# A change to a kernel

A Trainium2 kernel in Tile for eight cores. Each change is traced through the code before it is run; then its result is given, and at the end why.

## The inputs

From the reference program:

~~~python
D_MODEL = 1024
BATCH = 1
SEQ = 512
DEPTH = 2
N_A_LAYERS = DEPTH // 2
N_B_LAYERS = DEPTH - N_A_LAYERS
HEAD_DIM = 64
MIX_WIDTH = D_MODEL
MEM_HEADS = 4
MEM_WIDTH = MEM_HEADS * HEAD_DIM
MAIN_WIDTH = MIX_WIDTH - MEM_WIDTH
CHUNK = 128
A_GROUPS = 6
A_GROUP_DIM = MAIN_WIDTH // A_GROUPS
FOX_HEADS = MAIN_WIDTH // HEAD_DIM
Q_BLOCK = 128
N_MEM = 256
D_FF = -(-8 * D_MODEL // (3 * 256)) * 256
RMS_EPS = 1e-6
LN_EPS = 1e-5
FORGET_BIAS = 4.0
kernel_name = "yoco_gmlp_fox_memory_hybrid"
_drawn_inputs = setup_float32
def setup_float32(seed: int = 0) -> dict:
    key = jax.random.key(0)
    ks = jax.random.split(key, 24)
    f32 = jnp.float32
    def dense(k, shape, fan_in):
        return jax.random.normal(k, shape, f32) * (fan_in ** -0.5)
    def gain(k, shape):
        return 1.0 + 0.05 * jax.random.normal(k, shape, f32)
    x = jax.random.normal(ks[0], (BATCH, SEQ, D_MODEL), f32)
    mem = jax.random.normal(ks[1], (BATCH, N_MEM, D_MODEL), f32)
    w_shared_kv = jnp.concatenate([
        dense(ks[19], (D_MODEL, 2 * MAIN_WIDTH), D_MODEL),
        0.1 * dense(ks[20], (D_MODEL, FOX_HEADS), D_MODEL)], axis=-1)
    return {
        'x': x,
        'mem': mem,
        'ln_mix_pre': gain(ks[2], (DEPTH, D_MODEL)),
        'ln_mix_post': gain(ks[3], (DEPTH, D_MODEL)),
        'ln_ffn_pre': gain(ks[4], (DEPTH, D_MODEL)),
        'ln_ffn_post': gain(ks[5], (DEPTH, D_MODEL)),
        'ln_mem': gain(ks[6], (DEPTH, D_MODEL)),
        'w_mem_kv': dense(ks[7], (DEPTH, D_MODEL, 2 * MEM_WIDTH), D_MODEL),
        'w_out': dense(ks[8], (DEPTH, MIX_WIDTH, D_MODEL), MIX_WIDTH),
        'w_ffn_gate': dense(ks[9], (DEPTH, D_MODEL, D_FF), D_MODEL),
        'w_ffn_up': dense(ks[10], (DEPTH, D_MODEL, D_FF), D_MODEL),
        'w_ffn_down': dense(ks[11], (DEPTH, D_FF, D_MODEL), D_FF),
        'w_in_a': dense(ks[12], (N_A_LAYERS, D_MODEL, 2 * MAIN_WIDTH + MEM_WIDTH), D_MODEL),
        'w_spatial': dense(ks[13], (N_A_LAYERS, A_GROUPS, CHUNK, CHUNK), CHUNK),
        'b_spatial': 1.0 + 0.05 * jax.random.normal(ks[14], (N_A_LAYERS, A_GROUPS, CHUNK), f32),
        'ln_v_g': gain(ks[15], (N_A_LAYERS, MAIN_WIDTH)),
        'ln_v_b': 0.02 * jax.random.normal(ks[16], (N_A_LAYERS, MAIN_WIDTH), f32),
        'ln_shared': gain(ks[17], (D_MODEL,)),
        'w_shared_kv': w_shared_kv,
        'b_forget': FORGET_BIAS + 0.1 * jax.random.normal(ks[18], (FOX_HEADS,), f32),
        'w_in_b': dense(ks[21], (N_B_LAYERS, D_MODEL, MAIN_WIDTH + MEM_WIDTH), D_MODEL),
    }
def setup_float32(seed=0):
    import zlib
    import numpy as np
    out = dict(_drawn_inputs(seed))
    spreads = {}
    factors = {'ln_mem': 5.18,
     'ln_v_b': 5.969,
     'b_forget': 28.472,
     'b_spatial': 2.788,
     'ln_v_g': 4.021,
     'ln_shared': 8.0}
    for name, (base, spread) in spreads.items():
        noise = np.random.default_rng([zlib.crc32(name.encode()), seed]).standard_normal(out[name].shape)
        drawn = base * np.exp(spread * noise) if base else spread * noise
        out[name] = jnp.asarray(drawn.astype(out[name].dtype))
    for name, factor in factors.items():
        out[name] = (out[name] * factor).astype(out[name].dtype)
    return out
def setup_inputs():
    return {k: jnp.asarray(v).astype(jnp.bfloat16) for k, v in setup_float32(0).items()}
~~~

## The kernel

This version passes the check below. Parts that the changes do not touch are left out, as marked.

~~~python
import functools
import numpy as np
import concourse.bass as bass
from concourse import mybir
from concourse.libnrt import PhysicalAddress, get_dma_mask_from_physical, logical_to_physical_core_id
BF = mybir.dt.bfloat16
F32 = mybir.dt.float32
A = mybir.AluOpType
AF = mybir.ActivationFunctionType
AX = mybir.AxisListType
NODE = 128
NEG = -1.0e30
def input_shard_spec():
    q = ("core_b", "hbm")
    return {
        "w_ffn_gate": (None, None, q),
        "w_ffn_up": (None, None, q),
        "w_ffn_down": (None, q, None),
    }
@functools.cache
def phys_table(node4):
    return [logical_to_physical_core_id(lg, node4, trn_type="TRN2") for lg in range(NODE)]
@functools.cache
def reach(a, b):
    return get_dma_mask_from_physical(a, b)
def bf16(a):
    import ml_dtypes
    return np.asarray(a, dtype=np.float32).astype(ml_dtypes.bfloat16)
def const_arrays():
    ident = np.eye(128, dtype=np.float32)
    triu = np.triu(np.ones((128, 128), np.float32))
    sel = np.zeros((128, 3, 128), np.float32)
    for h in range(3):
        for b in range(3):
            sel[32 * b + h, h, :] = 1.0
    c = np.concatenate([ident, triu, sel.reshape(128, 384)], axis=1)
    m = np.zeros((2, 128, 768), np.float32)
    p = np.arange(128)[:, None]
    for g in range(2):
        k = np.arange(256)[None, :]
        m[g, :, 0:256] = np.where(k <= g * 128 + p, 0.0, NEG)
        k = np.arange(512)[None, :]
        m[g, :, 256:768] = np.where(k <= (3 - g) * 128 + p, 0.0, NEG)
    return bf16(c), bf16(m)
def kernel(tc, ins, outs):
    nc = tc.nc
    out = outs[0]
# ... lines 48 to 53 left out
    with (
        tc.sbuf_pool(name="w", bufs=1) as W,
        tc.sbuf_pool(name="wk", bufs=2) as S,
        tc.psum_pool(name="pa", bufs=4) as PA,
        tc.psum_pool(name="py", bufs=2) as PY,
        tc.psum_pool(name="ps", bufs=1) as PS,
        tc.psum_pool(name="pz", bufs=1) as PZ,
    ):
        def wt(shape, dt, name):
            return W.tile(shape, dt, name=name)
        def st(shape, dt, name):
            n = int(np.prod(shape[1:])) * (4 if dt == F32 else 2)
            for size, bufs in ((512, 4), (768, 6), (1024, 7), (1536, 5), (2048, 3)):
                if size // 2 < n <= size and n >= 300:
                    big = S.tile([128, size // 4], F32, name=name, tag="c%d" % size, bufs=bufs)
                    v = big[0:shape[0], 0:(n + 3) // 4]
                    if dt != F32:
                        v = v.bitcast(dt)
                    if len(shape) == 3:
                        v = v.rearrange("p (a b) -> p a b", a=shape[1])
                    return v
            return S.tile(shape, dt, name=name, tag=name)
        def pa(shape, dt, name):
            return PA.tile(shape, dt, name=name, tag="a")
        xt = [wt([128, 1024], BF, f"x{i}") for i in range(2)]
        xo = [wt([32, 1024], BF, f"xo{i}") for i in range(2)]
        cons = wt([128, 640], BF, "cons")
        ident = cons[:, 0:128]
        triu = cons[:, 128:256]
        mask = wt([128, 768], BF, "mask")
        wv0 = wt([128, 8, 256], BF, "wv0")
# ... lines 85 to 94 left out
        wd = [wt([128, 6, 1024], BF, f"wd{l}") for l in range(2)]
        wkf = wt([128, 8, 195], BF, "wkf")
        wv1 = wv0
        wq1 = wuq
        bfg = wt([67, 1], BF, "bfg")
        kp = lambda ap: ap.rearrange("(k p) c -> p k c", p=128)
        sp = nc.sync
        rowx = [g * 128, (3 - g) * 128]
        X = ins["x"][0]
        act = nc.scalar
        gains = [("ln_mix_pre", 0), ("ln_mem", 1), ("ln_mix_post", 2), ("ln_ffn_pre", 3), ("ln_ffn_post", 4)]
        def load_gain(eng, n, i):
            eng.dma_start(out=gstk[16 * i:16 * i + 16, :], in_=ins[n].rearrange("l (k p) -> (l k) p", p=128))
        act.dma_start(out=cons[:, 0:256], in_=cdram[:, 0:256])
        load_gain(act, *gains[0])
        load_gain(act, *gains[1])
# ... lines 111 to 114 left out
        def load_wmk(l):
            for v in range(2):
                sp.dma_start(out=wmk[l][:, :, 64 * v:64 * v + 64],
                             in_=kp(ins["w_mem_kv"][l, :, bass.ds(256 * v + t * 64, 64)]))
# ... lines 119 to 127 left out
        def load_wo(l):
            w = ins["w_out"][l]
            for q in range(2):
                sp.dma_start(out=wo[l][64 * q:64 * q + 64, 0, :], in_=w[bass.ds(t * 192 + 64 * q, 64), :])
            sp.dma_start(out=wo[l][0:64, 1, :], in_=w[bass.ds(t * 192 + 128, 64), :])
            sp.dma_start(out=wo[l][64:128, 1, :], in_=w[bass.ds(768 + t * 64, 64), :])
# ... lines 134 to 139 left out
        def load_96(dst, src):
            for k0 in (0, 3, 6):
                n = min(3, 8 - k0)
                for k in range(k0, k0 + n):
                    sp.dma_start(out=dst[0:96, k, :], in_=src[0:96, k, :])
                sp.dma_start(out=dst[96:128, k0:k0 + n, :], in_=src[96:128, k0:k0 + n, :])
        def load_ffn(l):
            wg = ins["w_ffn_gate"][l].rearrange("(k p) c -> p k c", p=128)
            wu = ins["w_ffn_up"][l].rearrange("(k p) c -> p k c", p=128)
            load_96(wgu[l][:, :, 0:704], wg)
            for k in range(4):
                sp.dma_start(out=wgu[l][:, 2 * k:2 * k + 2, 704:768], in_=wu[:, 2 * k:2 * k + 2, 640:704])
            load_96(wgu[l][:, :, 768:1408], wu[:, :, 0:640])
            for k in range(6):
                for q in range(2 if k < 5 else 1):
                    sp.dma_start(out=wd[l][64 * q:64 * q + 64, k, :],
                                 in_=ins["w_ffn_down"][l, 128 * k + 64 * q:128 * k + 64 * q + 64, :])
        load_ffn(0)
        skv = ins["w_shared_kv"]
        k2 = [slice(2 * k, 2 * k + 2) for k in range(4)]
        def wmk_piece(l, v, k):
            sp.dma_start(out=wmk[l][:, k, 64 * v:64 * v + 64],
                         in_=kp(ins["w_mem_kv"][l, :, bass.ds(256 * v + t * 64, 64)])[:, k, :])
        for k in k2:
            sp.dma_start(out=wkf[:, k, 0:192], in_=kp(skv[:, bass.ds(t * 192, 192)])[:, k, :])
            wmk_piece(1, 0, k)
        sp.dma_start(out=wkf[:, :, 192:195], in_=kp(skv[:, bass.ds(1536 + t * 3, 3)]))
        sp.dma_start(out=bfg[64:67, :], in_=ins["b_forget"][bass.ds(t * 3, 3)].unsqueeze(1))
        def load_l1():
            for k in k2:
                sp.dma_start(out=wv1[:, k, 0:192], in_=kp(skv[:, bass.ds(768 + t * 192, 192)])[:, k, :])
                wmk_piece(1, 1, k)
            for k in k2:
                sp.dma_start(out=wq1[:, k, 0:192], in_=kp(ins["w_in_b"][0, :, bass.ds(t * 192, 192)])[:, k, :])
                sp.dma_start(out=wq1[:, k, 192:256], in_=kp(ins["w_in_b"][0, :, bass.ds(768 + t * 64, 64)])[:, k, :])
            sp.dma_start(out=cons[:, 256:640], in_=cdram[:, 256:640])
            for q in range(2):
                sp.dma_start(out=mask[:, 384 * q:384 * q + 384], in_=mdram[bass.ds(g, 1)].rearrange("a p c -> p (a c)")[:, 384 * q:384 * q + 384])
            load_wo(1)
            load_ffn(1)
# ... lines 180 to 185 left out
        nc.vector.memset(onesf[:], 1.0)
        csp = wt([128, 512], BF, "csp")
        nc.vector.memset(csp[:], 0.0)
        idf = wt([128, 128], F32, "idf")
        nc.vector.tensor_copy(idf[:], ident)
        zb = PZ.tile([128, 512], F32, name="zb")
        def fill(n):
            for _ in range(n):
                nc.tensor.matmul(zb[:, 256:512], ones[:], wide[:], start=True, stop=True)
        wide = wt([128, 256], BF, "wide")
        nc.vector.memset(wide[:], 0.0)
        gT = wt([128, 88], F32, "gT")
        gps0 = pa([128, 32], BF, "gps0")
        nc.tensor.transpose(gps0[:], gstk[0:32, :], ident[0:32, 0:32])
        nc.vector.tensor_copy(gT[:, 0:32], gps0[:])
        def prep_gains():
            gps = pa([128, 88], BF, "gps")
            nc.tensor.transpose(gps[:], gstk[:], ident[0:88, 0:88])
            nc.vector.tensor_copy(gT[:, 32:88], gps[:, 32:88])
        GI = {"mix_pre": 0, "mem": 1, "mix_post": 2, "ffn_pre": 3, "ffn_post": 4}
        def gain(n, l):
            i = GI[n]
            return gT[:, 16 * i + 8 * l:16 * i + 8 * l + 8]
        wsT = wt([128, 3, 128], BF, "wsT")
        def prep_spatial():
            wps = pa([128, 3, 128], BF, "wps")
            for j in range(3):
                nc.tensor.transpose(wps[:, j, :], wsp[:, j, :], ident)
            nc.vector.tensor_tensor(wsT[:], wps[:], triu.unsqueeze(1).to_broadcast([128, 3, 128]), op=A.mult)
        eps_r = wt([128, 1], F32, "eps_r")
        eps_l = wt([128, 1], F32, "eps_l")
        nc.vector.memset(eps_r[:], 1e-6)
        nc.vector.memset(eps_l[:], 1e-5)
        def rstd_act(ss, shape, scale, eps, name):
            ln = st(shape, F32, name + "l")
            nc.scalar.activation(ln[:], ss, AF.Ln, bias=eps[0:shape[0], :], scale=scale)
            r = st(shape, F32, name + "r")
            nc.scalar.activation(r[:], ln[:], AF.Exp, scale=-0.5)
            return r
        def rstd(ss, shape, scale, eps, name):
            v = st(shape, F32, name + "v")
            nc.vector.tensor_scalar(v[:], ss, scale, eps, op0=A.mult, op1=A.add)
            r = st(shape, F32, name + "r")
            nc.gpsimd.tensor_tensor(r[:], v[:], mhalf[0:shape[0], 0:shape[1]], op=A.pow)
            return r
        def sumsq(src, name):
            junk = st([128, 1024], BF, "xh")
            ss = st([128, 1], F32, name + "ss")
            nc.scalar.activation(junk[:], src, AF.Square, accum_out=ss[:])
            return ss
        def row_pow(dst, ss, name):
            v = st([128, 1], F32, name + "v")
            nc.vector.tensor_scalar(v[:], ss[:], 1.0 / 1024, 1e-6, op0=A.mult, op1=A.add)
            nc.gpsimd.tensor_tensor(dst, v[:], mhalf[:, 0:1], op=A.pow)
        def row_diag(r):
            diag = st([128, 128], F32, "diag")
            nc.vector.tensor_scalar(diag[:], idf[:], r, None, op0=A.mult)
            return diag
        def row_mm(diags):
            ps = PS.tile([128, 128 * len(diags)], F32, name="rbps", tag="s")
            for n, d in enumerate(diags):
                nc.tensor.matmul(ps[:, 128 * n:128 * n + 128], onesf[:], d[:], start=True, stop=True)
            return ps
        def raw_T(src, dst, gcol):
            ps = pa([128, 8, 128], BF, "xps")
            for k in range(8):
                nc.tensor.transpose(ps[:, k, :], src[:, 128 * k:128 * k + 128], ident)
            for hf in range(2):
                c = slice(4 * hf, 4 * hf + 4)
                if gcol is None:
                    (nc.scalar.copy if hf else nc.vector.tensor_copy)(dst[:, c, :], ps[:, c, :])
                else:
                    nc.vector.tensor_tensor(dst[:, c, :], ps[:, c, :],
                                            gcol[:, c].unsqueeze(2).to_broadcast([128, 4, 128]), op=A.mult)
        hT = [wt([128, 8, 32], F32, f"hT{i}") for i in range(2)]
        def load_res(i):
            ps = PS.tile([128, 8, 32], BF, name="rps", tag="s")
            for k in range(8):
                nc.tensor.transpose(ps[:, k, :], xo[i][:, 128 * k:128 * k + 128], ident[0:32, 0:32])
            nc.vector.tensor_copy(hT[i][:], ps[:])
# ... lines 266 to 274 left out
        k_all = [wt([128, 2, 2, 128], BF, f"kall{i}") for i in range(2)]
        v_all = [wt([128, 2, 192], BF, f"vall{i}") for i in range(2)]
# ... lines 277 to 284 left out
        ) as cc:
# ... lines 286 to 316 left out
            def quad(fn_dst, fn_src):
                def plan(tt, gg):
                    return [(4 * gg + r, fn_dst(tt), fn_src(r), 4) for r in range(4)]
                return plan
            def evac_send(b, i, half, y, scale):
                dst = rs_src[b][i][:, half].rearrange("p r m j -> p m r j")
                src = y[:].rearrange("p m (r j) -> p m r j", r=4)
                nc.scalar.activation(dst[:, 0:2], src[:, 0:2], AF.Copy, scale=scale)
                nc.vector.tensor_scalar(dst[:, 2:4], src[:, 2:4], scale, None, op0=A.mult)
                exchange(quad(lambda tt: rs_rcv[b][i][:, half, tt, :],
                              lambda r: rs_src[b][i][:, half, r, :, :].rearrange("p m j -> p (m j)")),
                         [rs_rcv[b][i][:, half, :, :]])
            def out_mm(y, half, lhs, rhs, kset, first, last):
                for m in range(4):
                    for n, (k, kk) in enumerate(kset):
                        c = 128 * (4 * half + m)
                        nc.tensor.matmul(y[:, m, :], lhs[0:kk, k, c:c + 128], rhs[0:kk, k, :],
                                         start=(first and n == 0 and m == 0),
                                         stop=(last and n == len(kset) - 1 and m == 3))
            def outproj(b, i, lhs, rhs):
                for half in range(2):
                    y = PY.tile([128, 4, 128], F32, name="y", tag="y")
                    out_mm(y, half, lhs, rhs, [(0, 128), (1, 128)], True, True)
                    evac_send(b, i, half, y, 1.0)
            def colsum(sq, i, n):
                ss = zb[:, 64 * i + 32 * n:64 * i + 32 * n + 32]
                for k in range(8):
                    nc.tensor.matmul(ss, ones[:], sq[:, k, :], start=(k == 0), stop=(k == 7))
                return ss
            def bc(r):
                return r[:].unsqueeze(1).to_broadcast([128, 8, 32])
            def gbc(gn):
                return gn.unsqueeze(2).to_broadcast([128, 8, 32])
            def boundary(b, i, g_post, g_pre):
# ... lines 351 to 370 left out
                if b == 3:
                    yield
                    return
                if g_pre is not None:
                    hg = st([128, 8, 32], F32, "hg")
                    nc.vector.tensor_tensor(hg[:], hT[i][:], gbc(g_pre), op=A.mult)
                    hg = hg[:]
                else:
                    hg = hT[i][:]
                yield
# ... lines 381 to 391 left out
            memT = wt([128, 8, 256], BF, "memT")
            kTm = [wt([128, 256], F32, f"kTm{l}") for l in range(2)]
            vm = [wt([128, 2, 64], BF, f"vm{l}") for l in range(2)]
            rmc = wt([128, 2], F32, "rmc")
            rmb = wt([128, 256], F32, "rmb")
            def mem_T(m):
                ps = pa([128, 8, 128], BF, "xps")
                for k in range(8):
                    nc.tensor.transpose(ps[:, k, :], mem[:, m, 128 * k:128 * k + 128], ident)
                for hf in range(2):
                    c = slice(4 * hf, 4 * hf + 4)
                    nc.vector.tensor_copy(memT[:, c, 128 * m:128 * m + 128], ps[:, c, :])
            def scale_wmk(l):
                nc.gpsimd.tensor_tensor(wmk[l][:], wmk[l][:], gain("mem", l).unsqueeze(2).to_broadcast([128, 8, 128]), op=A.mult)
            def mem_k_mm(l):
                ps = pa([128, 256], F32, "mk")
                for k in range(8):
                    nc.tensor.matmul(ps[64:128, :], wmk[l][:, k, 0:64], memT[:, k, :], start=(k == 0), stop=(k == 7))
                return ps
            def mem_v_mm(l):
                pv = pa([128, 2, 64], F32, "mv")
                for m in range(2):
                    for k in range(8):
                        nc.tensor.matmul(pv[:, m, :], memT[:, k, 128 * m:128 * m + 128], wmk[l][:, k, 64:128],
                                         start=(k == 0), stop=(k == 7))
                return pv
            def mem_k_ev(l, ps):
                nc.vector.tensor_tensor(kTm[l][64:128, :], ps[64:128, :], rmb[64:128, :], op=A.mult)
            def mem_v_ev(l, pv):
                for m in range(2):
                    nc.scalar.activation(vm[l][:, m, :], pv[:, m, :], AF.Copy, scale=rmc[:, m:m + 1])
            def mem_kv(l):
                ps, pv = mem_k_mm(l), mem_v_mm(l)
                mem_k_ev(l, ps)
                mem_v_ev(l, pv)
            def softmax(lgs, name):
                nms, ps_, pns = [], [], []
                for lg, n in lgs:
                    mx = st([128, 1], F32, name + "mx%d" % len(nms))
                    nc.vector.reduce_max(mx[:], lg, axis=AX.X)
                    nm = st([128, 1], F32, name + "nm%d" % len(nms))
                    nc.vector.tensor_scalar(nm[:], mx[:], -0.125, None, op0=A.mult)
                    nms.append(nm)
                for (lg, n), nm in zip(lgs, nms):
                    p = st([128, n], F32, name + "p")
                    sm = st([128, 1], F32, name + "sm%d" % len(ps_))
                    nc.scalar.activation(p[:], lg, AF.Exp, bias=nm[:], scale=0.125, accum_out=sm[:])
                    ps_.append((p, sm))
                for (lg, n), (p, sm) in zip(lgs, ps_):
                    ri = st([128, 1], F32, name + "ri%d" % len(pns))
                    nc.vector.reciprocal(ri[:], sm[:])
                    pn = st([128, n], BF, name + "pn")
                    nc.vector.tensor_scalar(pn[:], p[:], ri[:], None, op0=A.mult)
                    pns.append(pn)
                return pns
            def pv_out(pn, n, vlist, oslice, name, eng):
                nt = n // 128
                pt = PY.tile([128, nt, 128], BF, name=name + "pt", tag="y")
                for j in range(nt):
                    nc.tensor.transpose(pt[:, j, :], pn[:, 128 * j:128 * j + 128], ident)
                pts = st([128, nt, 128], BF, name + "pts")
                eng(pts[:], pt[:])
                for j in range(nt):
                    nc.tensor.matmul(oslice, vlist[j], pts[:, j, :], start=(j == 0), stop=(j == nt - 1))
            def mem_logits(l, q):
                lg = pa([128, 256], F32, "mlg")
                nc.tensor.matmul(lg[:], q, kTm[l][64:128, :], start=True, stop=True)
                return lg
            def mem_v(l):
                return [vm[l][:, m, :] for m in range(2)]
            aT = [wt([128, 8, 128], BF, f"aT{i}") for i in range(2)]
            gv = [wt([128, 192], F32, f"gv{i}") for i in range(2)]
            ug = [wt([128, 2, 128], BF, f"ug{i}") for i in range(2)]
            rbc2 = wt([128, 256], F32, "rbc")
            rbc = [rbc2[:, 0:128], rbc2[:, 128:256]]
            q0 = [wt([128, 128], F32, f"q0{i}") for i in range(2)]
            mix = [[wt([128, 2, 128], BF, f"mix{l}{i}") for i in range(2)] for l in range(2)]
            def l0_x(i):
                ps = pa([128, 8, 128], BF, "xps")
                for k in range(8):
                    nc.tensor.transpose(ps[:, k, :], xt[i][:, 128 * k:128 * k + 128], ident)
                for hf in range(2):
                    c = slice(4 * hf, 4 * hf + 4)
                    nc.vector.tensor_tensor(aT[i][:, c, :], ps[:, c, :],
                                            gain("mix_pre", 0)[:, c].unsqueeze(2).to_broadcast([128, 4, 128]), op=A.mult)
            rx = [wt([128, 1], F32, f"rx{i}") for i in range(2)]
            def l0_v(i):
                r = rx[i]
                pv = pa([128, 192], F32, "pv")
                for k in range(8):
                    nc.tensor.matmul(pv[:], aT[i][:, k, :], wv0[:, k, 0:192], start=(k == 0), stop=(k == 7))
                nc.scalar.activation(gv[i][:], pv[:], AF.Gelu_apprx_tanh, scale=r[:], accum_out=st_src[i][:, 0:1])
                junk = st([128, 192], BF, "junkv")
                nc.scalar.activation(junk[:], gv[i][:], AF.Square, accum_out=st_src[i][:, 1:2])
                exchange(quad(lambda tt: st_rcv[i][:, tt, :], lambda r: st_src[i][:]), [st_rcv[i][:]], expected=1200)
            def l0_uq_mm(i):
                pu = pa([128, 2, 128], F32, "pu")
                for o, w in ((pu[64:128, 1, :], lambda k: wq0[:, k, :]), (pu[:, 0, :], lambda k: wuq[:, k, 0:128]),
                             (pu[0:64, 1, :], lambda k: wuq[:, k, 128:192])):
                    for k in range(8):
                        nc.tensor.matmul(o, w(k), aT[i][:, k, :], start=(k == 0), stop=(k == 7))
                return pu
            def l0_uq_ev(i, pu):
                nc.vector.tensor_tensor(q0[i][64:128, :], pu[64:128, 1, :], rbc[i][64:128, :], op=A.mult)
                un = st([128, 2, 128], F32, "un")
                nc.vector.tensor_tensor(un[:, 0, :], pu[:, 0, :], rbc[i], op=A.mult)
                nc.vector.tensor_tensor(un[0:64, 1, :], pu[0:64, 1, :], rbc[i][0:64, :], op=A.mult)
                nc.scalar.activation(ug[i][:, 0, :], un[:, 0, :], AF.Gelu_apprx_tanh)
                nc.scalar.activation(ug[i][0:64, 1, :], un[0:64, 1, :], AF.Gelu_apprx_tanh)
            def l0_mem(i, pn):
                o = PS.tile([128, 128], F32, name="om", tag="s")
                pv_out(pn, 256, mem_v(0), o[64:128, :], "m0", nc.vector.tensor_copy)
                nc.vector.tensor_copy(mix[0][i][64:128, 1, :], o[64:128, :])
            def l0_ln(i):
# ... lines 506 to 509 left out
                nc.vector.tensor_tensor(mv[:], t2[:, 0, :], t2[:, 1, :], op=A.add)
                nc.vector.tensor_scalar(mv[:], mv[:], 1.0 / 768, None, op0=A.mult)
                m2 = st([128, 1], F32, "m2")
                nc.vector.tensor_tensor(m2[:], mv[:, 0:1], mv[:, 0:1], op=A.mult)
# ... lines 514 to 524 left out
            def l0_mix(i, vn):
                s = pa([128, 2, 128], F32, "sps")
                for j in range(3):
                    o = s[64 * (j % 2):64 * (j % 2) + 64, j // 2, :]
                    nc.tensor.matmul(o, vn[:, 64 * j:64 * j + 64], wsT[:, j, :], start=True, stop=False)
                    nc.tensor.matmul(o, ones[0:1, 0:64], brow[0:1, j, :], start=False, stop=True)
                return s
            def l0_mix_ev(i, s):
                nc.vector.tensor_tensor(mix[0][i][:, 0, :], ug[i][:, 0, :], s[:, 0, :], op=A.mult)
                nc.vector.tensor_tensor(mix[0][i][0:64, 1, :], ug[i][0:64, 1, :], s[0:64, 1, :], op=A.mult)
            def l0_out(i):
                outproj(0, i, wo[0], mix[0][i])
            hff = [wt([128, 6, 128], BF, f"hff{i}") for i in range(2)]
            def ffn(l, i):
                f = ag_rcv[2 * l][i]
                h = hff[i]
                k03, k36 = [(0, 128), (1, 128), (2, 128)], [(3, 128), (4, 128), (5, 128)]
                def gu_mm(o, col):
                    for k in range(8):
                        nc.tensor.matmul(o, wgu[l][:, k, col:col + 128], f[:, :, k, :], start=(k == 0), stop=(k == 7))
                for half in range(2):
                    pg = pa([128, 3, 128], F32, "pg")
                    pu = pa([128, 3, 128], F32, "pu2")
                    nu = 3 - half
                    for c in range(3):
                        gu_mm(pg[:, c, :], 128 * (3 * half + c))
                        if half == 1 and c == 1:
                            yield
                    yield
                    for c in range(nu):
                        gu_mm(pu[:, c, :], 768 + 128 * (3 * half + c))
                    yield
                    e = st([128, 3, 128], F32, "ffe")
                    nc.scalar.activation(e[:], pg[:], AF.Exp, scale=-1.0)
                    ln = st([128, 3, 128], F32, "ffn")
                    nc.scalar.activation(ln[:], e[:], AF.Ln, bias=1.0)
                    sg = st([128, 3, 128], F32, "sg")
                    nc.scalar.activation(sg[:], ln[:], AF.Exp, scale=-1.0)
                    yield
                    t1 = st([128, 3, 128], F32, "t1")
                    nc.vector.tensor_tensor(t1[:], sg[:], pg[:], op=A.mult)
                    nc.vector.tensor_tensor(h[:, 3 * half:3 * half + nu, :], t1[:, 0:nu, :], pu[:, 0:nu, :], op=A.mult)
                    if half == 1:
                        nc.vector.tensor_tensor(h[0:64, 5, :], t1[0:64, 2, :], pg[64:128, 2, :], op=A.mult)
                    yield
                ys = [PY.tile([128, 4, 128], F32, name="y", tag="y") for _ in range(2)]
                for half in range(2):
                    out_mm(ys[half], half, wd[l], h, k03, True, False)
                    yield
                for half in range(2):
                    out_mm(ys[half], half, wd[l], h, k36, False, True)
                    evac_send(2 * l + 1, i, half, ys[half], 1.0)
                    yield
            def scale_w(w, n, g0):
                for k in range(8):
                    nc.vector.tensor_scalar(w[:, k, 0:n], w[:, k, 0:n], gT[:, g0 + k:g0 + k + 1], None, op0=A.mult)
            bff = wt([67, 1], F32, "bff")
            q1 = [wt([128, 2, 128], BF, f"q1{i}") for i in range(2)]
            def l1_proj(i):
                a = ag_rcv[1][i]
                pk = pa([128, 2, 128], F32, "pk")
                for c, w_ in ((1, 67), (0, 128)):
                    for k in range(8):
                        nc.tensor.matmul(pk[0:w_, c, :], wkf[:, k, 128 * c:128 * c + w_], a[:, :, k, :],
                                         start=(k == 0), stop=(k == 7))
                ac = st([128, 8, 128], BF, "ac")
                nc.vector.tensor_copy(ac[:].rearrange("p k (r j) -> p k r j", r=4), a[:].rearrange("p r k j -> p k r j"))
                z = st([67, 4, 128], F32, "fz")
                fr = slice(64, 67)
                nc.vector.tensor_scalar(z[fr, 0, :], pk[fr, 1, :], bff[fr, :], None, op0=A.add)
                nc.vector.scalar_tensor_tensor(out=z[fr, 1, :], in0=z[fr, 0, :], scalar=-1.0, in1=z[fr, 0, :],
                                               op0=A.mult, op1=A.max)
                nc.scalar.copy(k_src[i][0:64, 1, :], pk[0:64, 1, :])
                nc.scalar.activation(z[fr, 2, :], z[fr, 1, :], AF.Exp, scale=-1.0)
                nc.scalar.copy(k_src[i][:, 0, :], pk[:, 0, :])
                nc.scalar.activation(z[fr, 3, :], z[fr, 2, :], AF.Ln, bias=1.0)
                nc.vector.tensor_scalar(z[fr, 0, :], z[fr, 0, :], 0.0, -8.0, op0=A.min, op1=A.mult)
                nc.vector.scalar_tensor_tensor(out=f_src[i][fr, :], in0=z[fr, 3, :], scalar=8.0, in1=z[fr, 0, :],
                                               op0=A.mult, op1=A.add)
                yield
                pv = pa([128, 192], F32, "pv1")
                for k in range(8):
                    nc.tensor.matmul(pv[:], ac[:, k, :], wv1[:, k, 0:192], start=(k == 0), stop=(k == 7))
                nc.scalar.copy(v_src[i][:], pv[:])
                def plan(tt, gg):
                    slot = gg if i == 0 else 1 - gg
                    res = []
                    for d in range(2):
                        dst = 4 * d + tt
                        res.append((dst, k_all[i][:, slot, :, :].rearrange("p c s -> p (c s)"),
                                    k_src[i][:].rearrange("p c s -> p (c s)"), 4))
                        res.append((dst, v_all[i][:, slot, :], v_src[i][:], 3))
                        res.append((dst, f_all[i][64:67, slot, :], f_src[i][64:67, :], 1))
                    return res
                exchange(plan, [k_all[i][:], v_all[i][:], f_all[i][:]], expected=2200)
                yield
                pq = pa([128, 2, 128], F32, "pq")
                for c in range(2):
                    for k in range(8):
                        nc.tensor.matmul(pq[:, c, :], wq1[:, k, 128 * c:128 * c + 128], a[:, :, k, :],
                                         start=(k == 0), stop=(k == 7))
                yield
                nc.scalar.copy(q1[i][:], pq[:])
                nc.vector.tensor_copy(q0[i][64:128, :], pq[64:128, 1, :])
                yield
            cum = wt([67, 512], F32, "cum")
            def l1_cum(i):
                fr = slice(64, 67)
                cs = slice(256 * i, 256 * i + 256)
                fs = f_all[i][fr, :, :].rearrange("p a s -> p (a s)")
                init = 0.0 if i == 0 else cum[fr, 255:256]
                nc.vector.tensor_tensor_scan(cum[fr, cs], ones[fr, 0:1].to_broadcast([3, 256]), fs, init, op0=A.mult, op1=A.add)
                r = cum[fr, cs]
                nc.vector.tensor_copy(csp[0:3, cs], r)
                nc.vector.tensor_tensor(csp[32:35, cs], r, csp[0:3, cs], op=A.subtract)
                yield
                d = st([67, 256], F32, "csd")
                nc.vector.tensor_tensor(d[fr, :], r, csp[0:3, cs], op=A.subtract)
                nc.vector.tensor_tensor(csp[64:67, cs], d[fr, :], csp[32:35, cs], op=A.subtract)
                yield
            def l1_attn(i):
                n = 256 if i == 0 else 512
                mk = mask[:, 0:256] if i == 0 else mask[:, 256:768]
                op = PS.tile([128, 2, 128], F32, name="op", tag="s")
                lgs, pns = [], []
                for h in range(3):
                    ps_ = slice(64 * (h % 2), 64 * (h % 2) + 64)
                    c = h // 2
                    lg = pa([128, n], F32, "lg")
                    nc.tensor.matmul(lg[:], ident, mk, start=True, stop=False)
                    for b in range(n // 256):
                        nc.tensor.matmul(lg[:, 256 * b:256 * b + 256], q1[i][ps_, c, :], k_all[b][ps_, :, c, :],
                                         start=False, stop=False)
                    nc.tensor.matmul(lg[:], cons[:, 256 + 128 * h:384 + 128 * h], csp[:, 0:n], start=False, stop=True)
                    if h:
                        yield
                    lgs.append(lg)
                mlg = mem_logits(1, q0[i][64:128, :])
                yield
                pns = softmax([(lg[:], n) for lg in lgs] + [(mlg[:], 256)], "f%d" % i)
                yield
                for h in range(3):
                    ps_ = slice(64 * (h % 2), 64 * (h % 2) + 64)
                    vl = [v_all[j // 2][:, j % 2, 64 * h:64 * h + 64] for j in range(n // 128)]
                    pv_out(pns[h], n, vl, op[ps_, h // 2, :], "f%d" % i, nc.vector.tensor_copy if h != 1 else nc.scalar.copy)
                    yield
                pv_out(pns[3], 256, mem_v(1), op[64:128, 1, :], "m1", nc.scalar.copy)
                nc.vector.tensor_copy(mix[1][i][:], op[:])
                l1_out(i)
                yield
            def l1_out(i):
                outproj(2, i, wo[1], mix[1][i])
            def last(i):
                yield from bnd(3, i)
                yield
                final(i)
                yield
            def final(i):
                hb = st([128, 8, 32], BF, "hb")
                nc.vector.tensor_copy(hb[:], hT[i][:])
                ps = PS.tile([32, 8, 128], BF, name="fps", tag="s")
                for k in range(8):
                    nc.tensor.transpose(ps[:, k, :], hb[:, k, :], ident)
                nc.vector.tensor_copy(o_src[i][:], ps[:].rearrange("p k f -> p (k f)"))
                def plan(tt, gg):
                    slot = gg if i == 0 else 1 - gg
                    return [(d, o_all[i][32 * tt:32 * tt + 32, slot, :], o_src[i][:], 2) for d in range(8)]
                exchange(plan, [o_all[i][:]], expected=2500)
                nc.sync.dma_start(out=out[0, 256 * i:256 * i + 256, :].rearrange("(a p) d -> p a d", p=128), in_=o_all[i][:])
            ET = mybir.EngineType
            def merge(order, **gens):
                for ch in order.split():
                    next(gens[ch[0]], None)
                for g_ in gens.values():
                    for _ in g_:
                        pass
            def bnd(b, i):
                n = "mix_post" if b % 2 == 0 else "ffn_post"
                return boundary(b, i, gain(n, b // 2), gain("ffn_pre", b // 2) if b % 2 == 0 else None)
            FB = "F F F B B F F B B B F F F B F B B F F F F"
            with tc.manual_schedule(engines={ET.PE, ET.Activation, ET.DVE, ET.Pool}):
                nc.vector.memset(k_src[0][64:128, 1, :], 0.0)
                nc.vector.memset(k_src[1][64:128, 1, :], 0.0)
                for i in range(2):
                    nc.vector.memset(hff[i][64:128, 5, :], 0.0)
                    nc.gpsimd.memset(wd[i][64:128, 5, :], 0.0)
                ssA = sumsq(xt[0][:], "xn")
                row_pow(rx[0][:], ssA, "xn")
                l0_x(0)
                fill(3)
                ssB = sumsq(xt[1][:], "xn")
                row_pow(rx[1][:], ssB, "xn")
                l0_x(1)
                l0_v(0)
                scale_wmk(0)
                mem_T(0)
                mem_T(1)
                dA, dB = [row_diag(rx[i][:]) for i in range(2)]
                ssM = [sumsq(mem[:, m, :], "mn%d" % m) for m in range(2)]
                for m in range(2):
                    row_pow(rmc[:, m:m + 1], ssM[m], "mn")
                l0_v(1)
                rb = row_mm([dA, dB])
                nc.scalar.copy(rbc2[:], rb[:])
                dM = [row_diag(rmc[:, m:m + 1]) for m in range(2)]
                fill(3)
                puA = l0_uq_mm(0)
                rbm = row_mm(dM)
                nc.scalar.copy(rmb[:], rbm[:])
                lnA, lnB = l0_ln(0), l0_ln(1)
                puB = l0_uq_mm(1)
                l0_uq_ev(0, puA)
                next(lnA)
                mk = mem_k_mm(0)
                l0_uq_ev(1, puB)
                nc.scalar.preload_act_table_set("natural_log_exp_and_others")
                mem_k_ev(0, mk)
                vnA = next(lnA)
                mlgA = mem_logits(0, q0[0][64:128, :])
                mlgB = mem_logits(0, q0[1][64:128, :])
                prep_spatial()
                sA = l0_mix(0, vnA)
                mv = mem_v_mm(0)
                next(lnB)
                pns = softmax([(mlgA[:], 256), (mlgB[:], 256)], "m0")
                mem_v_ev(0, mv)
                vnB = next(lnB)
                l0_mix_ev(0, sA)
                l0_mem(0, pns[0])
                sB = l0_mix(1, vnB)
                l0_mix_ev(1, sB)
                l0_out(0)
                prep_gains()
                l0_mem(1, pns[1])
                load_res(0)
                l0_out(1)
                load_l1()
                load_res(1)
                b = bnd(0, 0)
                for n in range(8):
                    next(b)
                    if n in (0, 2, 4):
                        fill(4)
                fill(6)
                merge("B B B F B B F B F B B", F=ffn(0, 0), B=bnd(0, 1))
                nc.vector.tensor_copy(bff[64:67, :], bfg[64:67, :])
                def scales():
                    scale_w(wkf, 195, 80)
                    yield
                    scale_wmk(1)
                    yield
                    scale_w(wv1, 192, 80)
                    yield
                    scale_w(wq1, 256, 8)
                    yield
                merge("F F S F B B F F B B B F F F S B F B B S F S F F F", F=ffn(0, 1), B=bnd(1, 0), S=scales())
                def kv1():
                    mem_kv(1)
                    yield
                merge("P P B B P B B B P K C B B B C", P=l1_proj(0), B=bnd(1, 1), K=kv1(), C=l1_cum(0))
                merge("A A A A P A P A A A P P", A=l1_attn(0), P=l1_proj(1))
                merge("C B B C B B B A A B B B A A A A A A", A=l1_attn(1), B=bnd(2, 0), C=l1_cum(1))
                merge(FB, F=ffn(1, 0), B=bnd(2, 1))
                merge(FB, F=ffn(1, 1), B=last(0))
                for _ in last(1):
                    pass
~~~

## The check

Each version is built for the chip and then run in the instruction-level simulator with its race detector on. The run must end, and the outputs must be finite and agree with the reference within bounds. A version can fail by a data race, a semaphore race, a deadlock, NaN or inf, wrong values, a read of memory that it has not written, or a refusal by the build. The simulator fills memory that was never written with NaN and refuses most reads of bytes that still belong to an earlier tile. Tile gives a tile its slot at its first write; tiles of one tag take their slots in the order in which the code first writes them, while other ready work may be reordered; a deadlock over slots is found when the kernel is built.

## Change 1, to the kernel above

~~~diff
--- before.py
+++ after.py
@@ -1,4 +1,5 @@
 import functools
+import itertools
 import numpy as np
 import concourse.bass as bass
 from concourse import mybir
@@ -578,6 +579,8 @@
             def scale_w(w, n, g0):
                 for k in range(8):
                     nc.vector.tensor_scalar(w[:, k, 0:n], w[:, k, 0:n], gT[:, g0 + k:g0 + k + 1], None, op0=A.mult)
+                    if k % 2:
+                        yield
             bff = wt([67, 1], F32, "bff")
             q1 = [wt([128, 2, 128], BF, f"q1{i}") for i in range(2)]
             def l1_proj(i):
@@ -589,6 +592,7 @@
                                          start=(k == 0), stop=(k == 7))
                 ac = st([128, 8, 128], BF, "ac")
                 nc.vector.tensor_copy(ac[:].rearrange("p k (r j) -> p k r j", r=4), a[:].rearrange("p r k j -> p k r j"))
+                yield
                 z = st([67, 4, 128], F32, "fz")
                 fr = slice(64, 67)
                 nc.vector.tensor_scalar(z[fr, 0, :], pk[fr, 1, :], bff[fr, :], None, op0=A.add)
@@ -645,31 +649,74 @@
             def l1_attn(i):
                 n = 256 if i == 0 else 512
                 mk = mask[:, 0:256] if i == 0 else mask[:, 256:768]
-                op = PS.tile([128, 2, 128], F32, name="op", tag="s")
-                lgs, pns = [], []
+                if i == 0:
+                    banks = [pa([128, 2, 256], F32, "lg") for _ in range(2)]
+                    lgs = [banks[h // 2][:, h % 2, :] for h in range(4)]
+                else:
+                    lgs = [pa([128, 512], F32, "lg")[:] for _ in range(3)] + [pa([128, 256], F32, "mlg")[:]]
+                new = [True, i == 1, True, i == 1]
                 for h in range(3):
                     ps_ = slice(64 * (h % 2), 64 * (h % 2) + 64)
                     c = h // 2
-                    lg = pa([128, n], F32, "lg")
-                    nc.tensor.matmul(lg[:], ident, mk, start=True, stop=False)
+                    nc.tensor.matmul(lgs[h], ident, mk, start=new[h], stop=False)
                     for b in range(n // 256):
-                        nc.tensor.matmul(lg[:, 256 * b:256 * b + 256], q1[i][ps_, c, :], k_all[b][ps_, :, c, :],
+                        nc.tensor.matmul(lgs[h][:, 256 * b:256 * b + 256], q1[i][ps_, c, :], k_all[b][ps_, :, c, :],
                                          start=False, stop=False)
-                    nc.tensor.matmul(lg[:], cons[:, 256 + 128 * h:384 + 128 * h], csp[:, 0:n], start=False, stop=True)
-                    if h:
-                        yield
-                    lgs.append(lg)
-                mlg = mem_logits(1, q0[i][64:128, :])
-                yield
-                pns = softmax([(lg[:], n) for lg in lgs] + [(mlg[:], 256)], "f%d" % i)
+                nc.tensor.matmul(lgs[3], q0[i][64:128, :], kTm[1][64:128, :], start=new[3], stop=i == 1)
                 yield
                 for h in range(3):
+                    nc.tensor.matmul(lgs[h], cons[:, 256 + 128 * h:384 + 128 * h], csp[:, 0:n],
+                                     start=False, stop=True)
+                yield
+                mx = st([128, 4], F32, "amx%d" % i)
+                nm = st([128, 4], F32, "anm%d" % i)
+                for h in ((0, 2) if i == 0 else (3, 0, 1, 2)):
+                    c = slice(h, h + 2 if i == 0 else h + 1)
+                    nc.vector.reduce_max(mx[:, c], banks[h // 2][:] if i == 0 else lgs[h], axis=AX.X)
+                    nc.vector.tensor_scalar(nm[:, c], mx[:, c], -0.125, None, op0=A.mult)
+                yield
+                order = range(4) if i == 0 else (3, 0, 1, 2)
+                p, sm = {}, {}
+                for h in order:
+                    nh = n if h < 3 else 256
+                    p[h] = st([128, nh], F32, "ap%d" % i)
+                    sm[h] = st([128, 1], F32, "asm%d%d" % (i, h))
+                    nc.scalar.activation(p[h][:], lgs[h], AF.Exp, bias=nm[:, h:h + 1], scale=0.125, accum_out=sm[h][:])
+                    yield
+                op = PS.tile([128, 2, 128], F32, name="op", tag="s")
+                pts = {}
+                def T(h):
+                    nh = n if h < 3 else 256
+                    ri = st([128, 1], F32, "ari%d%d" % (i, h))
+                    nc.vector.reciprocal(ri[:], sm[h][:])
+                    pn = st([128, nh], BF, "apn%d" % i)
+                    nc.vector.tensor_scalar(pn[:], p[h][:], ri[:], None, op0=A.mult)
+                    pt = PY.tile([128, nh // 128, 128], BF, name="apt", tag="y")
+                    for j in range(nh // 128):
+                        nc.tensor.transpose(pt[:, j, :], pn[:, 128 * j:128 * j + 128], ident)
+                    pts[h] = st([128, nh // 128, 128], BF, "apts%d" % i)
+                    (nc.scalar.copy if h % 2 else nc.vector.tensor_copy)(pts[h][:], pt[:])
+                def M(h):
+                    nt = (n if h < 3 else 256) // 128
                     ps_ = slice(64 * (h % 2), 64 * (h % 2) + 64)
-                    vl = [v_all[j // 2][:, j % 2, 64 * h:64 * h + 64] for j in range(n // 128)]
-                    pv_out(pns[h], n, vl, op[ps_, h // 2, :], "f%d" % i, nc.vector.tensor_copy if h != 1 else nc.scalar.copy)
-                    yield
-                pv_out(pns[3], 256, mem_v(1), op[64:128, 1, :], "m1", nc.scalar.copy)
+                    for j in range(nt):
+                        v = v_all[j // 2][:, j % 2, 64 * h:64 * h + 64] if h < 3 else vm[1][:, j, :]
+                        nc.tensor.matmul(op[ps_, h // 2, :], v, pts[h][:, j, :], start=(j == 0), stop=(j == nt - 1))
+                o = list(order)
+                T(o[0])
+                yield
+                T(o[1])
+                yield
+                M(o[0])
+                T(o[2])
+                yield
+                M(o[1])
+                T(o[3])
+                yield
+                M(o[2])
+                M(o[3])
                 nc.vector.tensor_copy(mix[1][i][:], op[:])
+                yield
                 l1_out(i)
                 yield
             def l1_out(i):
@@ -763,27 +810,28 @@
                 b = bnd(0, 0)
                 for n in range(8):
                     next(b)
-                    if n in (0, 2, 4):
+                    if n in (0, 3, 4):
                         fill(4)
                 fill(6)
                 merge("B B B F B B F B F B B", F=ffn(0, 0), B=bnd(0, 1))
                 nc.vector.tensor_copy(bff[64:67, :], bfg[64:67, :])
                 def scales():
-                    scale_w(wkf, 195, 80)
-                    yield
+                    yield from scale_w(wkf, 195, 80)
                     scale_wmk(1)
-                    yield
-                    scale_w(wv1, 192, 80)
-                    yield
-                    scale_w(wq1, 256, 8)
-                    yield
-                merge("F F S F B B F F B B B F F F S B F B B S F S F F F", F=ffn(0, 1), B=bnd(1, 0), S=scales())
+                    yield from scale_w(wv1, 192, 80)
+                    yield from scale_w(wq1, 256, 8)
+                merge("F F S S S S F B B F F B B B F F F S S S S B F B B S S S S F F F F", F=ffn(0, 1), B=bnd(1, 0), S=scales())
                 def kv1():
                     mem_kv(1)
                     yield
-                merge("P P B B P B B B P K C B B B C", P=l1_proj(0), B=bnd(1, 1), K=kv1(), C=l1_cum(0))
-                merge("A A A A P A P A A A P P", A=l1_attn(0), P=l1_proj(1))
-                merge("C B B C B B B A A B B B A A A A A A", A=l1_attn(1), B=bnd(2, 0), C=l1_cum(1))
+                def filler(n):
+                    while True:
+                        fill(n)
+                        yield
+                X = filler(4)
+                merge("P P P B B P B P K B B C X B B C B", P=l1_proj(0), B=bnd(1, 1), K=kv1(), C=l1_cum(0), X=itertools.islice(X, 1))
+                merge("A A P A A A P A A P A A P A A P A A C C", A=l1_attn(0), P=l1_proj(1), C=l1_cum(1))
+                merge("A A A B B A B B A A A B B B B A A A A A A A", A=l1_attn(1), B=bnd(2, 0))
                 merge(FB, F=ffn(1, 0), B=bnd(2, 1))
                 merge(FB, F=ffn(1, 1), B=last(0))
                 for _ in last(1):
~~~

### Trace

1. Hunks, in order.
 - `import itertools`: a module name.
 - `scale_w`: becomes a generator that yields after each odd `k`.
 - `l1_proj`: a new yield after the `ac` copy. It holds `pk` (tag "a") and `ac` (c2048) across it.
 - `l1_attn`: for i=0, two "lg" tiles `[128, 2, 256]` F32 hold four logit blocks. For i=1, four "a" tiles. Start flags come from `new`. The softmax is inlined with names amx, anm, ap, asm, ari, apn and apts. `op` (tag "s") is first written later. `T` and `M` replace `pv_out`.
 - Main part: fills move from n=2 to n=3, `scales` uses `yield from`, a `filler` is added, and four merge strings change.

2. Does every `scale_w` still run? The printed callers are the three `yield from scale_w(...)` lines. Each yields at k=1,3,5,7, so four times, and twelve in all. The merge string holds 4+4+4 = 12 S. `scale_wmk(1)` runs on the fifth. Even an undercount would be drained by `for _ in g_: pass`. Closed.

3. Does `X = filler(4)` hang the drain? `itertools.islice(X, 1)` ends after one item. The fill writes `zb[:, 256:512]` with start=True, which clears the bits of the whole bank. A `colsum` group in `zb[:, 0:256]` runs its k=0..7 with no yield inside, so no group is open then. The moved fill at n=3 meets the same line. `X` formerly named `ins["x"][0]`; its uses are in left-out load lines, which the printed order places earlier.

4. Do the yields match the strings? `l1_proj` yields after `ac`, after the forget-gate work, after `exchange`, after `pq`, and at the end: five, and both strings hold five P. `l1_attn` yields at scores, at `cons`, at max, four times in the exps, at T, T, M+T and M+T, after the `mix` copy, and after `l1_out`: 13. The attn(0) string has 2+3+2+2+2+2 = 13 A. The attn(1) string has 14, and `next(..., None)` absorbs one.
 C for i=1 now runs after P3 has issued the `f_all[1]` exchange, and before `l1_attn(1)` reads `csp[:, 0:512]`. attn(0) reads `csp[:, 0:256]` only, filled by `l1_cum(0)` in the earlier merge. Closed.

5. Can tag "a" (4 buffers) stall? In attn(0) two banks are held; P1 takes the third for `pk`, and P3's `pv1` is written after A3..A5, with `pk` read out in P2. `pq` then follows in P4, when A4..A7 have read both logit banks. attn(1) takes all four; the old code took three lg plus one mlg, also four. Whether boundary(2,0) takes one is in left-out lines. No cycle is visible.

6. Can the SBUF classes stall? For i=0 each `ap0` is 256×4 = 1024 bytes, so four of seven c1024. `apn0` and `apts0` are 512 bytes in c512, with four buffers. At T(o[2]) the live ones are pts of o[1], pn and the new pts, since M(o[0]) came before. For i=1, three `ap1` of 2048 bytes use all three c2048 and are held while BBBB runs. The printed boundary tile `hg` is 128×8×32 F32, 1024 bytes per partition, so c1024. The left-out part cannot be counted. The small tags fall from 32 to 20, so space shrinks.

7. Is `op` sound? `M(h)` runs its whole j loop, start to stop, before another M. Heads 0 and 2 share quadrants 0-1 at different columns, but each sum is complete when the next start clears bits. Head 3 writes `op[64:128, 1, :]` from `vm[1][:, j, :]`, filled by `mem_kv(1)`. All four blocks are written before `nc.vector.tensor_copy(mix[1][i][:], op[:])`. Closed.

8. Are max and exp operands legal? `reduce_max` over `[128, 2, 256]` on X gives two values, and the output is `mx[:, 0:2]`, then `mx[:, 2:4]`. For i=1 each slice is one column. PSUM is read by DVE and ACT with one PSUM input. The biases `nm[:, h:h+1]` are written before the exps. Closed.

9. Do two logit groups in one bank lose a sum? `new = [True, False, True, False]` for i=0. Head 0's ident matmul clears the 2 KiB bank on all four quadrants and sets columns 0:256. Head 1's ident, with start=False on columns 256:512, finds clear bits and overwrites; its q·k adds. Head 2 clears bank 1; `lgs[3]` overwrites clear columns. The `cons` matmuls then add to heads 0..2. The Trainium skill gives just this idiom: first_mm only on the first matmul in a bank, with disjoint columns. `lgs[3]` has stop=False, and the skill says last_mm has no effect. The values are right if the writes land.

10. Do the writes into one bank come from row tiles that may run together? For i=0, PE's order is the code's, under `manual_schedule`. Bank 0: ident (rows 0-127), `q1[0][0:64, 0, :]` (rows 0-63), ident (rows 0-127), `q1[0][64:128, 0, :]` (rows 64-127). A full-array matmul stands between the two half-row ones.
 Bank 1: ident for h=2 (rows 0-127), then `q1[0][0:64, 1, :]` with `k_all[0][0:64, :, 1, :]` (rows 0-63, columns 0:256), then at once `nc.tensor.matmul(lgs[3], q0[i][64:128, :], kTm[1][64:128, :], ...)` (rows 64-127, columns 256:512). Both outputs cover partitions 0-127 of bank 1.

11. Does anything order those two? Their output columns are disjoint and both are TensorE instructions, so they have only queue order. The skill's PSUM page says different row tiles cannot access one PSUM bank at the same time and that software must synchronise them; two such writes raise the collision error even though both are TensorE. The TensorE page says row-tile matmuls run concurrently. Tile's bank tracker gives two TensorE instructions queue order only, which is stated as insufficient across row tiles, with the advice of a separate PSUM tile per row tile.
 In the code before, `mem_logits` wrote its own `mlg` tile, hence another bank. Here the two share `banks[1]`. No full-row matmul, wait or yield lies between them; the `cons` matmuls come after.

12. Does the dtype close it? The first is bf16, the second F32 (`q0`, `kTm`). The collision concerns bank and quadrant, not dtype. The Trainium skill does not say that an F32 matmul waits for the other row tile. Each is K=64, M=128, so both are 64-row tiles at rows 0 and 64. Not closed.

13. Does i=1 repeat it? There each `lgs` is a separate "a" tile, so head 2 and the memory block lie in different banks. Only i=0 is exposed.

14. Weighing. Yields, slots, accumulation bits and operands close on printed lines. The remaining fault is the unordered pair of half-row matmuls in bank 1 of `l1_attn(0)`, adjacent in PE order on every core. It is a PSUM bank conflict with fixed adjacency. The doubt is whether the detector judges an F32 and a bf16 row tile as concurrent. The forecast is a data race there.

Verdict before the run: it fails with a data race (chance of passing: 36 in 100).

### Result

The version failed with a data race.

~~~text
concourse.bass_interp.WorkerRaceCondition: Worker process crashed during simulation: 1 (exit code 1), 2 (exit code 1), 3 (exit code 1), 7 (exit code 1), 8 (exit code 1)
Worker 1 raised bass_rust.PsumBankConflict: PSUM bank conflict (core 0): PE WRITE(lg_9093) and the earlier PE WRITE(lg_9093) both use PSUM bank 3, partitions 0-31, and nothing orders them: the earlier instruction is PE instruction #1252 and engine PE is only synchronized with PE instructions through #1224. PSUM collision: two Tensor Engine matmuls from different row tiles (stationary operands at SBUF partitions 0 and 64, tiling mode 64x128) write the same PSUM bank quadrant (partitions 0-127 and 0-127) without ordering. The PE array runs different row tiles of one tiling mode concurrently; on  [cut]
Prior Instruction I-9096 :  PE Matmult wait:S[collective_13_88]>=16 out=[dt.float32@lg_9093_set:[[512, 128], [1, 256]]] in=[dt.bfloat16@kall0_263_set:[[512, 64], [256, 2], [1, 128]], dt.bfloat16@q10_299_set:[[256, 64], [1, 128]]] start_tensor_calc=False stop_tensor_calc=False tile_size=(64, 128) tile_position=(0, 0) ldweights=False  layer=timed_kernel
Current Instruction I-9098 :  PE Matmult out=[dt.float32@lg_9093_set+256:[[512, 128], [1, 256]]] in=[dt.bfloat16@kall0_263_set+32768:[[512, 64], [256, 2], [1, 128]], dt.bfloat16@q10_299_set+16384:[[256, 64], [1, 128]]] start_tensor_calc=False stop_tensor_calc=False tile_size=(64, 128) tile_position=(64, 0) ldweights=False  layer=timed_kernel
Prior Instruction Traceback:
File "kernel.py", line 833, in kernel
merge("A A P A A A P A A P A A P A A P A A C C", A=l1_attn(0), P=l1_proj(1), C=l1_cum(1))
File "kernel.py", line 744, in merge
next(gens[ch[0]], None)
File "kernel.py", line 663, in l1_attn
nc.tensor.matmul(lgs[h][:, 256 * b:256 * b + 256], q1[i][ps_, c
~~~

## Trying a fix

The message names two PE writes to PSUM bank 3 in `l1_attn(0)`. The prior instruction I-9096 is head 0, stationary at partition 0. The current one, I-9098, is head 1: output offset 256, `q10` offset 16384 = 64 × 256, hence partition 64. Both use mode 64x128, and only head 1's `ident` matmul stands between them. Step 10 took that matmul as a separation, but PE is synchronized only through #1224, before #1252; the text is cut after "on". The line `lgs = [banks[h // 2][:, h % 2, :] ...]` pairs heads 0 and 1. It also pairs head 2 with memory, the pair of step 11. A repair can put only one row tile in each bank: 0 with 2, 1 with 3. This keeps two banks; start flags and bias columns must follow.

~~~diff
--- before.py
+++ after.py
@@ -652,8 +652,8 @@
                 if i == 0:
                     banks = [pa([128, 2, 256], F32, "lg") for _ in range(2)]
-                    lgs = [banks[h // 2][:, h % 2, :] for h in range(4)]
+                    lgs = [banks[h % 2][:, h // 2, :] for h in range(4)]
                 else:
                     lgs = [pa([128, 512], F32, "lg")[:] for _ in range(3)] + [pa([128, 256], F32, "mlg")[:]]
-                new = [True, i == 1, True, i == 1]
+                new = [True, True, i == 1, i == 1]
                 for h in range(3):
                     ps_ = slice(64 * (h % 2), 64 * (h % 2) + 64)
@@ -682,5 +682,6 @@
                     p[h] = st([128, nh], F32, "ap%d" % i)
                     sm[h] = st([128, 1], F32, "asm%d%d" % (i, h))
-                    nc.scalar.activation(p[h][:], lgs[h], AF.Exp, bias=nm[:, h:h + 1], scale=0.125, accum_out=sm[h][:])
+                    mc = h if i == 1 else 2 * (h % 2) + h // 2
+                    nc.scalar.activation(p[h][:], lgs[h], AF.Exp, bias=nm[:, mc:mc + 1], scale=0.125, accum_out=sm[h][:])
                     yield
                 op = PS.tile([128, 2, 128], F32, name="op", tag="s")
~~~

Heads 0 and 2 now share rows 0-63 and one bank; head 1 and memory share rows 64-127 and the other. Each bank's first `ident` clears it, and its second block finds clear bits. The maxima come out in the order 0, 2, 1, 3, which `mc` maps back. No tile or slot is added. The risk is a fault hidden later, in the SBUF classes or the new merges beside the left-out `boundary` lines. A pass is likelier than not. Chance of passing: 80 in 100.

The patched version stopped with an error in the simulator.

~~~text
concourse.bass_interp.WorkerFailure: Worker process crashed during simulation: 1 (exit code 1), 2 (exit code 1), 3 (exit code 1), 4 (exit code 1), 5 (exit code 1), 6 (exit code 1), 8 (exit code 1)
Worker 1 raised RuntimeError: I-9104: start=False matmul into lg_9093 outside an open accumulation group in that PSUM bank (none started, already stopped, or the data belongs to another group): missing start=True?
(The other workers' errors are in this exception's `raised`, and on stderr.)
~~~

### A second try, on top of the first

The first fault is gone and another that it hid now shows: no bank conflict is reported, and the run reaches I-9104. From I-9096 and I-9098, the heads' products, the code order gives the rest: I-9099 and I-9100 for head 2, I-9101 for memory, I-9102 to I-9104 for the `cons` matmuls of heads 0, 1 and 2. With i=0, heads 0 and 2 share one bank and one open group. Head 0's `cons` line has stop=True and closes it, so head 2's, with start=False, lands outside a group. The original pairing had the same slip for heads 0 and 1. A repair must stop only at each bank's last matmul: head 2 for one, head 1 for the other. For i=1 every head has its own bank and keeps stop=True.

~~~diff
--- before.py
+++ after.py
@@ -667,5 +667,5 @@
                 for h in range(3):
                     nc.tensor.matmul(lgs[h], cons[:, 256 + 128 * h:384 + 128 * h], csp[:, 0:n],
-                                     start=False, stop=True)
+                                     start=False, stop=i == 1 or h > 0)
                 yield
                 mx = st([128, 4], F32, "amx%d" % i)
~~~

Head 0's `cons` matmul leaves its bank's group open and head 2's closes it; head 1's closes the other, where memory already had stop=False. `out_mm` already runs this way: four blocks in one bank, one stop at the end, then the reads. No tile, wait or sum changes. What remains is the risk of a later fault in `l1_attn(1)` or the rewritten merges, which no run has reached, and of the bias mapping being wrong. A pass is likely. Chance of passing: 86 in 100.

The patched version passed the check.

The run confirms that both messages are gone and outputs agree; on a chip the patched version was not run. The regrouping cures the conflict and keeps two banks for four blocks, so nothing is given up. The `stop` edit serves the simulator's group rule. The last forecast's "rewritten merges, which no run has reached" is too wide: the first traceback stands in the merge of `l1_attn(0)`. Doubts about `boundary` guessed at left-out lines.

## Why change 1 failed

The deciding rule, from the PSUM page and the message: different row tiles of one tiling mode must not write one bank × quadrant unordered. In the first passing kernel each head had its own `lg` tile, hence its own bank.

The second fault has its own rule, the simulator's: in this kernel a matmul with start=False needs an open accumulation group in its bank, and a stop closes that group for every block on its quadrants. So where several blocks share one start in a bank, the one stop belongs to the last matmul of that shared group.

On a chip the skill has overlapping writes from different row tiles raising error 1004 or giving wrong sums. Whether the intervening full-row matmul would prevent it for heads 0 and 1 is not settled; head 2 and `lgs[3]`, adjacent in the same version, have no such matmul between them, and no message shown reports that pair. The early stop would do nothing there, since `last_mm` has no observable effect.

The trace in hindsight. The forecast was right, and steps 10 and 11 found the right rule, but on another pair: head 2 and `lgs[3]` in the second bank. The message names heads 0 and 1.

Step 14 is false: "The remaining fault is the unordered pair of half-row matmuls in bank 1". The first bank's pair is also a fault to the checker. Step 10 had listed it and passed on after noting that "A full-array matmul stands between".

Step 9 judged the `stop` flag by the chip alone, and only for `lgs[3]`. It missed that head 0's `cons` matmul closes a group which its bank's second head still needs, which the simulator refuses. So step 14 is also too sure that accumulation bits "close on printed lines".

The F32 doubt of step 12 stays open, since both reported matmuls are bf16. In the patched version the step 11 pair no longer shares a bank. Steps 3, 5 and 6 rested partly on left-out lines, so step 14 overstates for slots too. The recounted yields (5, 13, 14 A in the string), 12 S and 32 to 20 tags hold.

To carry over. When a change packs several matmul outputs into one PSUM bank, list the start partition of each stationary operand and the quadrants that each output covers. Where two row tiles of one tiling mode would write the same quadrant of a bank, give each its own bank, or order the second write after the first by more than queue order. Do not take a full-row matmul between two row tiles as order: the checker did not. Where the packed blocks share one start, let only the last matmul of that group carry the stop.
